# A change to a kernel

A Trainium2 kernel in raw Bass. Each change is traced through the code before it is run; then its result is given, and at the end why.

## The inputs

From the reference program:

~~~python
D_MODEL = 1024
BATCH = 1
SEQ = 1024
DEPTH = 2
DEC_BATCH = 8
DEC_SEQ = 8
PAST_LEN = 8192
PAGE_SIZE = 128
N_EVEN = (DEPTH + 1) // 2
N_ODD = DEPTH // 2
RET_HEADS = 4
RET_DK = D_MODEL // 16
RET_DV = D_MODEL // 8
RET_KEY = RET_HEADS * RET_DK
RET_VALUE = RET_HEADS * RET_DV
RET_CHUNK = 128
ROPE_BASE = 10000.0
LRU_WIDTH = D_MODEL // 2
LRU_BLOCKS = 8
LRU_BLOCK = LRU_WIDTH // LRU_BLOCKS
CONV_W = 4
LRU_C = 8.0
GLA_HEADS = 4
GLA_KEY = D_MODEL // 2
GLA_VALUE = D_MODEL
GLA_DK = GLA_KEY // GLA_HEADS
GLA_DV = GLA_VALUE // GLA_HEADS
GLA_RANK = 16
GLA_TAU = 16.0
GLA_CHUNK = 64
D_FF = 4 * D_MODEL
EPS = 1e-6
EVEN_IN = 2 * RET_KEY + 2 * RET_VALUE + 2 * LRU_WIDTH
EVEN_SPLITS = (RET_KEY, 2 * RET_KEY, 2 * RET_KEY + RET_VALUE, 2 * RET_KEY + 2 * RET_VALUE,
               2 * RET_KEY + 2 * RET_VALUE + LRU_WIDTH)
EVEN_MIX = RET_VALUE + LRU_WIDTH
ODD_IN = 2 * GLA_KEY + 2 * GLA_VALUE + GLA_RANK
kernel_name = 'hybrid_retention_rglru_gla_decode_step'
~~~

The reference program's inputs, by name, type and shape:

~~~text
x_prompt: float32 [1, 1024, 1024]
x_sample: float32 [8, 8, 1024]
state_ret: float32 [1, 8, 4, 64, 128]
state_lru: float32 [1, 8, 512]
state_conv: float32 [1, 8, 3, 512]
state_gla: float32 [1, 8, 4, 128, 256]
norm_mix: float32 [2, 1024]
norm_mlp: float32 [2, 1024]
norm_final: float32 [1024]
w_in_even: float32 [1, 1024, 2560]
w_out_even: float32 [1, 1024, 1024]
conv_w: float32 [1, 4, 512]
conv_b: float32 [1, 512]
lru_w_a: float32 [1, 8, 64, 64]
lru_b_a: float32 [1, 512]
lru_w_i: float32 [1, 8, 64, 64]
lru_b_i: float32 [1, 512]
lru_lambda: float32 [1, 512]
w_in_odd: float32 [1, 1024, 3088]
gla_w_gate2: float32 [1, 16, 512]
gla_b_gate: float32 [1, 512]
gla_norm: float32 [1, 256]
w_out_odd: float32 [1, 1024, 1024]
w_up: float32 [2, 1024, 4096]
w_down: float32 [2, 4096, 1024]
~~~

## The kernel

This version passes the check below. Parts that the changes do not touch are left out, as marked.

~~~python
from contextlib import ExitStack
import numpy as np
import concourse.bass as bass
from concourse import mybir
ALU = mybir.AluOpType
ACT = mybir.ActivationFunctionType
AX = mybir.AxisListType
F32 = mybir.dt.float32
F32R = mybir.dt.float32r
U32 = mybir.dt.uint32
P = 128
D = 1024
KT = D // P
SEQ = 1024
NS, LS = 8, 8
TS = NS * LS
# ... lines 17 to 22 left out
CHUNKS = [(c * CH, CH) for c in range(SEQ // CH)] + [(SEQ, TS)]
LAST = len(CHUNKS) - 1
RH, RDK, RDV = 4, 64, 128
# ... lines 26 to 67 left out
def second(n):
# ... lines 69 to 73 left out
def ms_bank(r, g):
    return MS_BANK[g] if r else 6
# ... lines 76 to 90 left out
G_OH = G_MASKS + TS + SLEVELS * TS // 2
G_RS = G_OH + NS
# ... lines 93 to 136 left out
def norm_bank(g, h):
    return 6 if (g, h) == (2, RH - 1) else NORM_BANK[h]
# ... lines 139 to 170 left out
def odd_schedule():
# ... lines 172 to 175 left out
    first = [part for turn in range(3) for part in prepare(0, turn)]
# ... lines 177 to 179 left out
    for h in range(GH):
        fill = fillers(h)
        for p, c in enumerate(ORDER):
# ... lines 183 to 205 left out
            if c == LAST:
# ... lines 207 to 236 left out
def build(nc, xT, ws, prm_in, csa, csg, cs_in, wla, wli, wg2_in, st_ret, st_lru, st_conv, st_gla,
          yT, retp_o, rets_o, lru_o, conv_o, glap_o, glas_o, x_spill):
    ctx = ExitStack()
    with ctx:
        def sb(name, shape, dt=F32):
            return ctx.enter_context(nc.sbuf_tensor(name, shape, dt))
        def freed(name, shape, dt=F32):
            with nc.sbuf_tensor(name, shape, dt) as t:
                return t
        def sem(name):
            return ctx.enter_context(nc.semaphore(name))
        X = sb("X", [P, 8, T])
        RA0 = freed("RA0", [P, 2, 8, T], F32R)
        GA = freed("GA", [P, 16, T])
        RA1 = sb("RA1", [P, 2, 8, T], F32R)
        EB = freed("EB", [P, 16, T])
        RB = sb("RB", [P, 2, 8, T], F32R)
        WR = sb("WR", [P, 2, 1024])
        WH = sb("WH", [P, 2, 1024], F32R)
        WL = sb("WL", [P, 2, 1024], F32R)
        WS = freed("WS", [P, 2, 768], F32R)
        CST = sb("CST", [P, 1536])
# ... lines 259 to 265 stand in the diff
        SMALL = sb("SMALL", [P, N_SMALL + T])
        EV = OD = SMALL[:, 0:N_SMALL]
        TR = SMALL[:, N_SMALL:N_SMALL + T]
        LW = TR[:, 0:1024].rearrange("p (w f n) -> p w f n", w=2, f=4)
# ... lines 270 to 278 left out
        KM = [w.rearrange("p (b d) -> p b d", b=2) for w in (EV[0:TS, 2648:3160], EV[0:TS, 768:1280])]
        SM = EV[:, 1024:1368]
        MIXED = [4, 5, 6, 7, 0, 1, 2, 3]
        PS = ctx.enter_context(nc.psum_tensor("PS", [P, 8, 512], F32))
# ... lines 283 to 308 left out
        consts_set = sem("consts_set")
# ... lines 310 to 325 left out
        gl_high, gl_ready, x0_ready, gn_sum = sem("gl_high"), sem("gl_ready"), sem("x0_ready"), sem("gn_sum")
# ... lines 327 to 331 left out
        gn_sq, gn_ms, gn_log, gn_rs, gn_done = sem("gn_sq"), sem("gn_ms"), sem("gn_log"), sem("gn_rs"), sem("gn_done")
# ... lines 333 to 349 left out
        def bank_free(n, g, o, two, after_two):
            if two and o == 1:
                return 6 * n + g + 1
            if second(n - 1) or apart(n) or apart(n - 1):
                return 6 * n - 12 + 2 * (g + 1)
            return 6 * n - 6 + (4 + g if after_two else 2 * (g + 1))
        def bank(n, g):
# ... lines 357 to 360 left out
            return 3 + g if second(n) or apart(n) else g
# ... lines 362 to 365 left out
        NB = EB[:, 0:2, :].rearrange("p a t -> p (a t)")[:, 0:RH * 384].rearrange("p (h n) -> p h n", h=RH)
# ... lines 367 to 372 left out
        gKM = GA[0:TS, 6, 0:NS * GDK].rearrange("p (b d) -> p b d", b=NS)
# ... lines 374 to 383 left out
        GDEC = OD[:, 2944:2960]
        gRT = [OD[:, 2560:2944], OD[:, 3072:3456]]
        rounded = RA1[:, :, :, :].rearrange("p a t n -> p (a t n)")[0:96, 7 * T + at[0]:]
        GLH, WGH = rounded[:, 0:T], rounded[:, T:T + GH * GDK]
# ... lines 388 to 393 stand in the diff
        gSP = lambda h: X[:, 2 * h, :]
        gB = lambda h: X[:, 2 * h + 1, :]
        RING = [3 * t + g for t in range(8) for g in range(3) if (t, g) not in ((6, 2), (7, 2))]
        def odd_dst(u, g):
# ... lines 398 to 415 left out
        def state(c, i=0, j=0):
            return {6: 14, 7: 15, LAST: 6 + 2 * i + j}.get(c, c)
# ... lines 418 to 428 left out
        def update(h, c, pair=0):
            return (2 * PAIRS + 4) * h + {6: 10, 7: 11, LAST: 6 + pair}.get(c, c)
# ... lines 431 to 444 left out
        def last_square(m, size):
            return SQ2[:, 416 * (m % 2):416 * (m % 2) + size]
        block = ctx.enter_context(nc.Block())
        @block.sync
        def _(sp):
# ... lines 450 to 457 left out
            sp.dma_start(CST[:, 0:N_CSA], csa).then_inc(csa_loaded, 16)
# ... lines 459 to 481 left out
        def _(pool):
            def parts(n, half, slot, first):
                pool.wait_ge(w_loaded[slot], 16 * half + 16)
                pool.wait_ge(gemm_done, 6 * n - 6)
                for q in range(QW):
                    nc.gpsimd.tensor_tensor(WH[:, slot, QC * q:QC * (q + 1)], WR[:, slot, QC * q:QC * (q + 1)],
                                            ZERO[:, 0:1].to_broadcast([P, QC]), ALU.add).then_inc(w_high, 1)
                for q in range(QW):
                    pool.wait_ge(w_high, QW * n + q + 1)
                    nc.gpsimd.tensor_tensor(WL[:, slot, QC * q:QC * (q + 1)], WR[:, slot, QC * q:QC * (q + 1)],
                                            WH[:, slot, QC * q:QC * (q + 1)].bitcast(F32), ALU.subtract).then_inc(w_split, 1)
            def low_part(n, slot):
                pool.wait_ge(w_high, QW * (n + 1))
                for q in range(QW):
                    nc.gpsimd.tensor_tensor(WL[:, slot, QC * q:QC * (q + 1)], WR[:, slot, QC * q:QC * (q + 1)],
                                            WH[:, slot, QC * q:QC * (q + 1)].bitcast(F32), ALU.subtract).then_inc(w_split, 1)
            def blocks(n, slot, sig):
# ... lines 499 to 506 left out
                nc.gpsimd.tensor_tensor(a22, a21, a22, ALU.add).then_inc(w_comb, 1)
                pool.wait_ge(w_comb, 4 * sig + 1)
                nc.gpsimd.tensor_tensor(a21, a11, a21, ALU.subtract).then_inc(w_comb, 1)
                pool.wait_ge(w_comb, 4 * sig + 2)
                nc.gpsimd.tensor_tensor(a11, a22, a11, ALU.subtract).then_inc(w_comb, 1)
                pool.wait_ge(w_comb, 4 * sig + 3)
                nc.gpsimd.tensor_tensor(a12, a12, a11, ALU.subtract).then_inc(w_comb, 1)
# ... lines 514 to 553 left out
            for j in range(4):
                n = N_STEPS - 4 + j
                pool.wait_ge(w_loaded[n % 2], 16 * (n // 2) + 16)
                nc.gpsimd.tensor_tensor(RB[:, 0, j, 0:1024], WR[:, n % 2, :], ZERO[:, 0:1].to_broadcast([P, 1024]),
                                        ALU.add).then_inc(w_high, QW)
                pool.wait_ge(w_high, QW * (n + 1))
                nc.gpsimd.tensor_tensor(RB[:, 1, j, 0:1024], WR[:, n % 2, :], RB[:, 0, j, 0:1024].bitcast(F32),
                                        ALU.subtract).then_inc(w_split, QW)
        @block.tensor
        def _(pe):
            def mm(out, lhsT, rhs, start, stop):
                return nc.tensor.matmul(out, lhsT, rhs, start=start, stop=stop, skip_group_check=True)
            def group(n, slot, g, src, tiles, w0, o=0, two=False, after_two=False, signal=2, part=None):
# ... lines 567 to 570 left out
                if not second(n) and not early(n, g) and part != 1:
# ... lines 572 to 574 left out
                for j, k in enumerate(tiles):
# ... lines 576 to 578 left out
                    mm(out, wh, hi, j == 0 and part != 1, False)
                    mm(out, wh, lo, False, False)
                    last = mm(out, wl, hi, False, j == len(tiles) - 1 and part != 0)
# ... lines 582 to 588 left out
            def first_step(n, src, f, norm=None, after_two=False, order=range(KT), between=None):
                slot = n % 2
                pe.wait_ge(w_split, QW * (n + 1))
                for at, k in enumerate(order):
# ... lines 593 to 596 left out
                    for g, (s, size) in enumerate(GROUPS):
# ... lines 598 to 607 left out
                        mm(out, wh, hi, at == 0, False)
                        mm(out, wh, lo, False, False)
                        last = mm(out, wl, hi, False, at == KT - 1)
                        if at == KT - 1:
                            last.then_inc(gemm_done, 2)
                if norm is not None:
# ... lines 614 to 620 stand in the diff
                pe.wait_ge(square_used, 7 * (r + 1))
                rms_group(0, r)
                if r:
                    rms_group(1, r)
# ... lines 625 to 627 left out
            def up_step(n, slot, j, free):
                pe.wait_ge(w_split, QW * (n + 1))
                for g, (s, size) in enumerate(GROUPS):
# ... lines 631 to 637 left out
                    for k in range(KT):
                        wh, wl = WH[:, slot, k * P:(k + 1) * P], WL[:, slot, k * P:(k + 1) * P]
                        hi, lo = RB[:, 0, k, s:s + size], RB[:, 1, k, s:s + size]
                        mm(out, wh, hi, k == 0, False)
                        mm(out, wh, lo, False, False)
                        last = mm(out, wl, hi, False, k == KT - 1)
                    last.then_inc(gemm_done, 2)
            def down_blocks(n, slot, j, layer, sig, made):
# ... lines 646 to 651 left out
                for name, slot_b, bank0, fresh in PRODUCTS:
# ... lines 653 to 674 left out
                    for half in range(2):
                        cols = slice(BN * half, BN * (half + 1))
                        out = PS[:, bank0 + half, 0:BN]
                        for k in range(2):
                            rows = slice(P * k, P * (k + 1))
                            hi, lo = BS[:, slot_b, 0, k, cols], BS[:, slot_b, 1, k, cols]
                            mm(out, wh[:, rows], hi, fresh and k == 0, False)
                            mm(out, wh[:, rows], lo, False, False)
                            last = mm(out, wl[:, rows], hi, False, k == 1)
# ... lines 684 to 687 left out
            def down_last(n, slot, j, layer):
                for o in range(2):
                    for g, (s, size) in enumerate(GROUPS):
# ... lines 691 to 699 left out
                        for q, k in enumerate(KORD):
                            cols = slice((4 * o + q) * P, (4 * o + q + 1) * P)
                            wh, wl = WH[:, slot, cols], WL[:, slot, cols]
                            hi, lo = H7[:, k, s:s + size], RAWR[:, k, s:s + size]
                            mm(out, wh, hi, q == 0, False)
                            mm(out, wh, lo, False, False)
                            last = mm(out, wl, hi, False, q == FCH - 1)
# ... lines 707 to 728 left out
            def last_down(n0):
                pe.wait_ge(a_low, 8)
                for g, (s, size) in enumerate(ENDS):
                    for m in range(KT):
# ... lines 733 to 742 left out
                        for i, k in enumerate(KORD):
                            at = (4 * (m % 2) + i) * P
                            wh, wl = RB[:, 0, m // 2, at:at + P], RB[:, 1, m // 2, at:at + P]
                            hi, lo = H7[:, k, s:s + size], RAWR[:, k, s:s + size]
                            mm(out, wh, hi, i == 0, False)
                            mm(out, wh, lo, False, False)
                            last = mm(out, wl, hi, False, i == FCH - 1)
# ... lines 750 to 753 left out
            def last_rms(g):
                s, size = ENDS[g]
                pe.wait_ge(square_used, 7 * 4 + 7 * (g + 1) - g // 2)
# ... lines 757 to 769 stand in the diff
                size = GROUPS[g][1]
                if h == 0:
                    pe.wait_ge(rn_sq, g + 1)
                    pe.wait_ge(kv_copied, 2 * before("RA", item))
                if h == 2:
# ... lines 775 to 781 stand in the diff
                kind = item[0]
                if kind in "GS":
                    u = item[1]
# ... lines 785 to 791 stand in the diff
                            half = range(KT // 2 * item[3], KT // 2 * (item[3] + 1))
                            group(u, u % 2, item[2], RA0, half, half[0], part=item[3])
                            continue
                        for g in (range(3) if kind == "G" else [item[2]]):
# ... lines 796 to 819 left out
                elif kind == "RA":
# ... lines 821 to 833 left out
                    if before("RCU", item):
                        pe.wait_ge(s_updated, state(LAST, PAIRS - 1, 0) + 1)
# ... lines 836 to 843 left out
                    for j in range(2):
                        out = PS[0:n, 5, 2 * n * j:2 * n * (j + 1)].rearrange("p (h t) -> p h t", h=2)
                        last = mm(out, KN[:, j, s:s + n], X[:, 2 * j:2 * j + 2, s:s + n], j == 0, j == 1)
# ... lines 847 to 889 left out
                elif kind == "RCU":
# ... lines 891 to 896 left out
                    else:
                        pe.wait_ge(s_updated, state(LAST, i, j) - RH + 1)
# ... lines 899 to 936 left out
            for item in odd:
# ... lines 938 to 964 left out
                elif kind == "A":
# ... lines 966 to 976 left out
                    if c == 7:
                        pe.wait_ge(gs_updated, update(h, LAST, PAIRS - 1) + 1)
# ... lines 979 to 987 left out
                elif kind == "A2":
                    h, c = item[1:]
                    score(h, c, range(SPLIT) if c < LAST else range(SLEVELS)).then_inc(gsc_done, 1)
                elif kind == "B":
# ... lines 992 to 1001 left out
                    if c == LAST:
                        for v in range(2):
                            mm(PS[:, 6, 128 * v:128 * v + TS], kvt[0:TS, 128 * (v + 1):128 * (v + 2)], gSCS[0:TS, :],
# ... lines 1005 to 1009 left out
                    if c:
                        for v in range(2):
                            mm(PS[:, 6, 128 * v:128 * (v + 1)], gST[:, 128 * v:128 * (v + 1)], gQD[e % 2][:, loc:loc + n],
                               v == 0, False)
                    for v in range(2):
                        last = mm(PS[:, 6, 128 * v:128 * (v + 1)], kvt[:, 128 * (v + 1):128 * (v + 2)], gSC[k % 2],
# ... lines 1016 to 1021 left out
                    mm(PS[:, 7, 0:256], kvt[:, 0:128], kvt[:, 128:384], True, True).then_inc(gu_done, 1)
                elif kind == "CO":
# ... lines 1024 to 1027 left out
                    for b in (2 * i, 2 * i + 1):
                        loc = SEQ - GROUPS[2][0] + LS * b
                        for v in range(2):
                            last = mm(PS[:, 6, 128 * v + LS * b:128 * v + LS * (b + 1)],
# ... lines 1032 to 1035 left out
                elif kind == "CU":
                    h, i = item[1:]
                    kvt = gKVT[place(h, LAST) % 2]
# ... lines 1039 to 1041 left out
                    if i == 1:
                        pe.wait_ge(gkv_copied, place(h, LAST) + 2)
                    else:
                        pe.wait_ge(gs_updated, update(h, LAST, max(i - 1, 0)))
                    for j in range(2):
                        last = mm(PS[:, CU_BANK[i], 256 * j:256 * (j + 1)], gKM[:, 2 * i + j, :], kvt[0:TS, 128:384], j == 0, j == 1)
                    last.then_inc(gu_done, 1)
                elif kind == "GNM":
                    h, g = item[1:]
                    size = GROUPS[g][1]
# ... lines 1052 to 1063 stand in the diff
                if m == 0:
                    first_step(n, RA1, 4, between=last_head_sum)
                else:
                    step(n, n % 2, RA1)
# ... lines 1068 to 1070 left out
        def _(act):
            count = [0]
            def link(ins):
                count[0] += 1
                ins.then_inc(act_step, 1)
                act.wait_ge(act_step, count[0])
# ... lines 1077 to 1088 left out
                A(dst[:, 0, k, :], X[:, k, :], ACT.Copy, scale=scale).then_inc(h_high, counts)
            def square(r, k, SQ):
                if k > 1:
                    act.wait_ge(square_used, 7 * r + k - 1)
# ... lines 1093 to 1099 stand in the diff
                logs()
                act.wait_ge(rs_log, 3 * (r + 1))
                for g in range(3):
                    A(RS[:, grp(g)], RS[:, grp(g)], ACT.Exp, scale=-0.5).then_inc(rs_ready, 1)
# ... lines 1104 to 1215 left out
            def last_log(g):
# ... lines 1217 to 1219 left out
                A(RS[:, end(g)], PS[:, 7, 0:size], ACT.Ln, bias=EPST[:, 0:1], scale=1.0 / D).then_inc(rs_log, 1)
            def last_exp(g):
                logs()
                act.wait_ge(rs_log, 3 * 4 + g + 1)
                A(RS[:, end(g)], RS[:, end(g)], ACT.Exp, scale=-0.5).then_inc(rs_ready, 1)
# ... lines 1225 to 1244 left out
            def first_square(k):
                A(RS[:, :] if k == 0 else EB[:, 8 + k, :], X[:, k, :], ACT.Square).then_inc(square_ready, 1)
# ... lines 1247 to 1257 left out
            A(LV[:, 2, :], LV[:, 1, :], ACT.Ln, bias=EPST[:, 1:2]).then_inc(lam_act, 1)
            for item in even:
# ... lines 1260 to 1333 left out
                elif kind == "RN1":
# ... lines 1335 to 1340 left out
                    A(NB[:, :, 0:size], X[:, 0:4, s:s + size], ACT.Square).then_inc(rn_sq, 1)
# ... lines 1342 to 1348 left out
                elif kind == "RN2":
# ... lines 1350 to 1352 left out
                    A(NB, NB, ACT.Exp, scale=-0.5).then_inc(rn_rs, 1)
# ... lines 1354 to 1365 left out
                elif kind == "RT":
                    logs()
                    act.wait_ge(rn_log, RH * 3)
                    for h in range(RH):
                        A(NB[:, h, 0:320], NB[:, h, 0:320], ACT.Exp, scale=-0.5).then_inc(rn_rs, 1)
# ... lines 1371 to 1383 left out
            act.dma_start(CST[:, 0:N_CSG], csg).then_inc(csg_loaded, 16)
# ... lines 1385 to 1388 left out
            for item in odd:
# ... lines 1390 to 1397 left out
                elif kind == "SPA":
# ... lines 1399 to 1404 left out
                    A(gB(h)[:, cols], gB(h)[:, cols], ACT.Ln, bias=EPST[:, 1:2]).then_inc(lg_soft, 1)
# ... lines 1406 to 1456 left out
                elif (kind == "B" and item[2] < LAST) or (kind == "CO" and item[2] == PAIRS - 1):
# ... lines 1458 to 1464 left out
                    if c == 6:
                        act.wait_ge(gs_updated, update(h, LAST, PAIRS - 1) + 1)
# ... lines 1467 to 1475 left out
                elif kind == "GNM":
# ... lines 1477 to 1479 left out
                    act.wait_ge(gn_ms, 3 * h + g + 1)
                    A(gSQ[:, 0:size], PS[:, 7, 0:size], ACT.Ln, bias=EPST[:, 0:1], scale=1.0 / GDV).then_inc(gn_log, 1)
                    logs()
                    act.wait_ge(gn_log, 3 * h + g + 1)
                    A(gSQ[:, 0:size], gSQ[:, 0:size], ACT.Exp, scale=-0.5).then_inc(gn_rs, 1)
# ... lines 1485 to 1491 left out
                elif kind in ("MIX", "MH"):
                    k = item[1]
                    if k == 0:
                        act.wait_ge(gsc_done, len(PLACES))
                        act.wait_ge(gkv_turned, len(PLACES))
                        act.wait_ge(gu_done, update(GH - 1, LAST, PAIRS - 1) + 1)
# ... lines 1498 to 1521 left out
        def _(dve):
# ... lines 1523 to 1529 left out
            def link(ins):
                step(ins)
                settle()
            def low(f, k, dst, gain, at=None, counts=1):
                dve.wait_ge(h_high, 8 * f + (k if at is None else at) + 1)
                hi = dst[:, 0, k, :].bitcast(F32)
                if gain is None:
                    V.tensor_tensor(dst[:, 1, k, :], X[:, k, :], hi, ALU.subtract).then_inc(h_low, 1)
                else:
                    V.scalar_tensor_tensor(dst[:, 1, k, :], X[:, k, :], prm(C_NORM + 8 * gain + k), hi,
                                           ALU.mult, ALU.subtract).then_inc(h_low, counts)
            def add_square(r, k, SQ):
# ... lines 1542 to 1546 left out
                V.tensor_tensor(RS[:, :], RS[:, :], SQ, ALU.add).then_inc(square_used, 1)
            def project(n, g, dst, norm):
# ... lines 1549 to 1551 left out
                V.tensor_tensor(dst, PS[:, bank(n, g), 0:size], RS[:, s:s + size], ALU.mult).then_inc(psum_free, 2)
            def outputs(n0, turn, f, gain, norm, at):
                for m in range(N_OUT):
                    dve.wait_ge(xr_loaded[m], 16 * (turn + 1))
                    for g, (s, size) in enumerate(GROUPS):
                        dve.wait_ge(gemm_done, 6 * (n0 + m) + 2 * (g + 1))
                        V.tensor_tensor(X[:, m, s:s + size], PS[:, bank(n0 + m, g), 0:size], EB[:, at(m), s:s + size],
                                        ALU.add).then_inc(psum_free, 2)
# ... lines 1560 to 1564 left out
            def mlp(n0, layer, f, gain, norm):
# ... lines 1566 to 1572 left out
                def combine(made, q):
                    made = made + 4 * q
                    first, second = RAW[:, 2 * q, :], RAW[:, 2 * q + 1, :]
# ... lines 1576 to 1581 left out
                    lower(slice(5, 7), pair_of(second)).then_inc(bs_low, 1)
                    dve.wait_ge(bs_low, made + 2)
                    V.tensor_tensor(b11, b12, b11, ALU.subtract).then_inc(bs_t, 1)
                    dve.wait_ge(bs_t, made + 1)
                    V.tensor_tensor(b12, b22, b12, ALU.subtract).then_inc(bs_t, 1)
                    dve.wait_ge(bs_t, made + 2)
                    V.tensor_tensor(b22, b22, b11, ALU.subtract).then_inc(bs_t, 1)
                    dve.wait_ge(bs_t, made + 3)
                    V.tensor_tensor(b21, b21, b22, ALU.subtract).then_inc(bs_t, 1)
                    dve.wait_ge(bs_high, made + 3)
                    lower(slice(1, 3), pair_of(first)).then_inc(bs_low, 1)
                    dve.wait_ge(bs_high, made + 4)
                    lower(slice(3, 5), pair_of(second)).then_inc(bs_low, 1)
                    dve.wait_ge(bs_low, made + 4)
                def block_low(k):
                    dve.wait_ge(a_high, 4 * layer + k + 1)
                    V.tensor_tensor(RAWR[:, k, :], RAW[:, k, :], H7[:, k, :].bitcast(F32), ALU.subtract).then_inc(a_low, 1)
# ... lines 1599 to 1633 left out
                def down(n, j):
                    for o in range(2):
                        for g, (s, size) in enumerate(GROUPS):
                            dve.wait_ge(gemm_done, 6 * n + 3 * o + g + 1)
                            x = X[:, 2 * j + o, s:s + size]
                            V.tensor_tensor(x, PS[:, LAST_BANK[o][g], 0:size], x, ALU.add).then_inc(psum_free, 1)
# ... lines 1640 to 1682 left out
            def end_s16(j):
                step(V.tensor_tensor(X[:, 2 * j, HT:T], X[:, 2 * j, HT:T], S16[:, j, :], ALU.add))
                both = pair_of(X[:, 2 * j + 1, :])
                step(V.tensor_tensor(both, both, S16[:, j, :].unsqueeze(1).to_broadcast([P, 2, HT]), ALU.add))
                settle()
            def last_add(g, m):
# ... lines 1689 to 1692 left out
                V.tensor_tensor(RS[:, end(g)], RS[:, end(g)], SQ2[:, 416 * (m % 2):416 * (m % 2) + size],
                                ALU.add).then_inc(square_used, 1)
            def scale_out(g, k):
                dve.wait_ge(rs_ready, 3 * 4 + g + 1)
                V.scalar_tensor_tensor(X[:, k, end(g)], X[:, k, end(g)], prm(C_NORM + 32 + k), RS[:, end(g)],
                                       ALU.mult, ALU.mult).then_inc(y_ready, 1)
            OUT_AT = [(0, 0, 0, 0, 0), (0, 2, 4, 6, 8), (0, 0, 1, 2, 3)]
            def last_down(n0):
                for g, (s, size) in enumerate(ENDS):
                    for m in range(KT):
# ... lines 1703 to 1709 left out
                        V.tensor_tensor(X[:, m, end(g)], PS[:, END_BANK[q % 7], 0:size], X[:, m, end(g)],
                                        ALU.add).then_inc(psum_free, 1)
# ... lines 1712 to 1719 left out
                        scale_out(g - 1, k)
                dve.wait_ge(rs_ready, 3 * 4 + 3)
                for k0, k1 in ((0, 3), (3, KT - 1)):
                    dve.wait_ge(y_scaled, k1)
# ... lines 1724 to 1732 stand in the diff
                if k > 1:
                    dve.wait_ge(square_used, k - 1)
                V.tensor_tensor(RS[:, :], RS[:, :], EB[:, 8 + k, :], ALU.add).then_inc(square_used, 1)
            dve.wait_ge(w_high, QW)
            V.tensor_tensor(WL[:, 0, :], WR[:, 0, :], WH[:, 0, :].bitcast(F32), ALU.subtract).then_inc(w_split, QW)
            for g in range(3):
                dve.wait_ge(h0_high, g + 1)
                V.scalar_tensor_tensor(RA0[:, 1, 0, grp(g)], X[:, 0, grp(g)], prm(C_NORM), RA0[:, 0, 0, grp(g)].bitcast(F32),
                                       ALU.mult, ALU.subtract).then_inc(h0_low, 1)
# ... lines 1742 to 1745 left out
            V.tensor_tensor(WL[:, 1, :], WR[:, 1, :], WH[:, 1, :].bitcast(F32), ALU.subtract).then_inc(w_split, QW)
            for k in range(1, KT):
                first_add(k)
            def decay_rates():
                dve.wait_ge(lam_act, 1)
                lam, e, logw = PRM[:, C_LAM:C_LAM + LT], LV[:, 1, :], LV[:, 2, :]
                link(V.tensor_scalar(LV[:, 3, :], e, 1.0, None, ALU.add))
                link(V.tensor_scalar(LV[:, 3, :], LV[:, 3, :], -1.0, None, ALU.add))
                link(V.tensor_scalar(LV[:, 4, :], LV[:, 3, :], 0.0, None, ALU.is_equal))
                link(V.tensor_tensor(LV[:, 3, :], LV[:, 3, :], LV[:, 4, :], ALU.add))
                link(V.reciprocal(LV[:, 5, :], LV[:, 3, :]))
                link(V.tensor_tensor(LV[:, 6, :], logw, e, ALU.mult))
                link(V.tensor_tensor(LV[:, 6, :], LV[:, 6, :], LV[:, 5, :], ALU.mult))
                link(V.tensor_tensor(LV[:, 4, :], LV[:, 4, :], e, ALU.mult))
                link(V.tensor_tensor(LV[:, 6, :], LV[:, 6, :], LV[:, 4, :], ALU.add))
                link(V.tensor_scalar(LV[:, 7, :], lam, -1.0, 0.0, ALU.mult, ALU.max))
                link(V.tensor_tensor(LV[:, 7, :], LV[:, 7, :], LV[:, 6, :], ALU.add))
                link(V.tensor_scalar(LV[:, 8, :], LV[:, 7, :], 8.0, None, ALU.mult))
# ... lines 1764 to 1766 left out
            def times_table(out, in_, col, cols):
                step(V.tensor_tensor(by_chunk(out), by_chunk(in_),
                                     CST[:, col:col + CH].unsqueeze(1).to_broadcast([P, LAST, CH]), ALU.mult))
                step(V.tensor_tensor(out[:, SEQ:T], in_[:, SEQ:T], CST[:, cols:cols + TS], ALU.mult))
            def mask_scores(c):
                k = EORDER.index(c)
                s, n = CHUNKS[c]
                col = A_MASK if c < LAST else A_MASKS
# ... lines 1775 to 1777 left out
                V.tensor_tensor(SC[k % 2][0:n, 0:RH * n], PS[0:n, 5, 0:RH * n], CST[0:n, col:col + RH * n],
                                ALU.mult).then_inc(sc_masked, 1)
            def mask_keys(i):
                kv = KVT[EORDER.index(LAST) % 2]
                V.tensor_tensor(KM[i % 2], kv[0:TS, 0:256].unsqueeze(1).to_broadcast([TS, 2, 256]),
                                CST[0:TS, A_OH + 2 * i:A_OH + 2 * i + 2].unsqueeze(2).to_broadcast([TS, 2, 256]),
                                ALU.mult).then_inc(km_built, 1)
            def early_low(h):
                dve.wait_ge(early_high, h + 1)
                step(V.tensor_tensor(RA1[:, 1, h, 0:768], X[:, h, 0:768], RA1[:, 0, h, 0:768].bitcast(F32), ALU.subtract))
            def late_low(h):
                dve.wait_ge(h_high, 8 + 4 + h + 1)
                last = V.tensor_tensor(RA1[:, 1, h, 768:T], X[:, h, 768:T], RA1[:, 0, h, 768:T].bitcast(F32), ALU.subtract)
                settle()
                last.then_inc(h_low, 1)
            for item in even:
# ... lines 1794 to 1829 left out
                elif kind == "L1":
# ... lines 1831 to 1835 left out
                    V.scalar_tensor_tensor(X[:, f, :], EB[:, 12 + f, :], 1.0, X[:, f, :], ALU.add, ALU.mult).then_inc(l1_dve, 1)
# ... lines 1837 to 1852 left out
                elif kind == "ROPE":
                    w = item[1]
                    first, second = EB[:, 2 * w, :], EB[:, 2 * w + 1, :]
# ... lines 1856 to 1934 left out
                elif kind == "RT":
# ... lines 1936 to 1938 left out
                    def late_norm(h):
                        x = X[:, h, grp(2)]
                        dve.wait_ge(rn_rs, 2 + h + 1)
                        V.tensor_tensor(x, x, NB[:, h, 0:320], ALU.mult).then_inc(mix_done, 1)
# ... lines 1943 to 1968 left out
            for item in odd:
                kind = item[0]
                if kind == "S" and item[3:] != (0,):
# ... lines 1972 to 1982 left out
                    elif UNITS[u][0] == "q":
# ... lines 1984 to 1986 left out
                        V.scalar_tensor_tensor(odd_dst(u, g), PS[:, bank(n, g), 0:size], float(GDK) ** -0.5, RS[:, s:s + size],
# ... lines 1988 to 1990 left out
                elif kind == "GL":
                    dve.wait_ge(gl_high, 2)
                    for out, of in ((WGH[64:96, :], WG2[64:96, :]), (GLH[32:64, :], GLR[32:64, :])):
                        V.tensor_tensor(out, of, out.bitcast(F32), ALU.subtract).then_inc(gl_ready, 1)
                elif kind == "L":
# ... lines 1996 to 2000 left out
                    V.tensor_scalar(gSP(h)[:, s:s + size], PS[:, lg_bank(i), 0:size], prm(C_BG + h), -1.0, ALU.add,
                                    ALU.mult).then_inc(lg_read, 1)
                elif kind == "SPD":
                    h, g0, g1 = item[1:]
                    cols = slice(GROUPS[g0][0], GROUPS[g1 - 1][0] + GROUPS[g1 - 1][1])
                    dve.wait_ge(lg_soft, nth("SPA", *item[1:]))
# ... lines 2007 to 2013 stand in the diff
                        if c < 3 * g1 - 1:
                            step(last)
                    settle()
                    last.then_inc(b_ready, 1)
                    dve.wait_ge(b_ready, nth(*item))
                elif kind == "KD":
# ... lines 2020 to 2025 left out
                    def to_last(a, b, n):
                        w = gB(h)[:, s + a:s + b].rearrange("p (c n) -> p c n", n=n)
                        return V.tensor_tensor(gKD[e % 2][:, a:b].rearrange("p (c n) -> p c n", n=n), w,
                                               w[:, :, n - 1:n].to_broadcast([P, (b - a) // n, n]), ALU.subtract)
# ... lines 2030 to 2035 left out
                elif kind == "X":
# ... lines 2037 to 2043 left out
                    mid = w[:, :, (1 << v) - 1:1 << v].to_broadcast([P, n // (2 << v), 2 << v])
                    V.tensor_tensor(gLV[e % 2][:, v, 0:n].rearrange("p (b n) -> p b n", n=2 << v), w, mid,
                                    ALU.subtract).then_inc(d_ready, 1)
# ... lines 2047 to 2076 left out
                elif kind == "A2":
# ... lines 2078 to 2080 left out
                    levels, col = (FINE, G_MASK) if c < LAST else (SLEVELS, G_MASKS)
# ... lines 2082 to 2086 left out
                    scores = gSCS[0:n, :] if c == LAST else gSC[k % 2]
                    keep = CST[:, :].bitcast(U32)
                    link(V.copy_predicated(scores, keep[0:n, col:col + n], flat[0:n, 0:n]))
                    for v in range(levels):
                        at = n + n // 2 * v
                        by_block = lambda w: w.rearrange("p (b n) -> p b n", n=1 << v)
                        last = V.copy_predicated(halves(scores, v)[1], by_block(keep[0:n, col + at:col + at + n // 2]),
                                                 by_block(flat[0:n, at:at + n // 2]))
                        if v < levels - 1:
                            link(last)
                    settle()
                    last.then_inc(gsc_masked, 1)
                    if c == LAST:
                        kvt = gKVT[k % 2]
                        dve.wait_ge(gkv_copied, k + 1)
                        V.tensor_tensor(gKM, kvt[0:TS, 0:GDK].unsqueeze(1).to_broadcast([TS, NS, GDK]),
                                        CST[0:TS, G_OH:G_OH + NS].unsqueeze(2).to_broadcast([TS, NS, GDK]),
                                        ALU.mult).then_inc(gkm_built, 1)
                elif kind == "B" and item[2] < LAST:
# ... lines 2106 to 2112 left out
                    else:
                        dve.wait_ge(gs_updated, u)
                        V.scalar_tensor_tensor(gST, gST, GDEC[:, c:c + 1], PS[:, 7, 0:256],
                                               ALU.mult, ALU.add).then_inc(gs_updated, 1)
                elif kind == "CU":
                    h, i = item[1:]
                    dve.wait_ge(gu_done, update(h, LAST, i) + 1)
                    for j in range(2):
                        b = 2 * i + j
                        last = V.scalar_tensor_tensor(gSB[:, b, :], gSB[:, b, :], GDEC[:, 8 + b:9 + b],
                                                      PS[:, CU_BANK[i], 256 * j:256 * (j + 1)], ALU.mult, ALU.add)
# ... lines 2124 to 2126 left out
                    last.then_inc(gs_updated, 1)
                elif kind == "GN1":
                    h, g = item[1:]
                    if (h, g) == (GH - 1, 2):
# ... lines 2131 to 2137 stand in the diff
                    if (h, g) == (GH - 1, 2):
                        dve.wait_ge(gmix_done, 24)
                    for v in range(2):
                        x = X[:, 2 * h + v, grp(g)]
                        last = V.scalar_tensor_tensor(x, x, prm(C_GN + v), gSQ[:, 0:GROUPS[g][1]], ALU.mult, ALU.mult)
# ... lines 2143 to 2155 left out
                elif kind == "MEL":
                    k = item[1]
                    dve.wait_ge(early_high, RH + k - 5)
                    step(V.tensor_tensor(RA1[:, 1, k, 0:768], X[:, k, 0:768], RA1[:, 0, k, 0:768].bitcast(F32), ALU.subtract))
                elif kind == "MT":
# ... lines 2161 to 2166 left out
                    V.tensor_tensor(RA1[:, 1, k, 768:T], X[:, k, 768:T], RA1[:, 0, k, 768:T].bitcast(F32),
                                    ALU.subtract).then_inc(h_low, 1)
# ... lines 2169 to 2178 left out
def constants():
# ... lines 2180 to 2187 left out
    ts = np.arange(TS)
# ... lines 2189 to 2191 left out
    for h in range(RH):
# ... lines 2193 to 2195 left out
        a[0:TS, A_MASKS + TS * h:A_MASKS + TS * (h + 1)] = scale * np.exp(-(ts % LS + 1)[:, None] * lg[h]) * same
    a[:, A_DQ:A_DQ + CH] = np.exp((i + 1)[None] * lg_part)
    a[:, A_DQS:A_DQS + TS] = np.exp((ts % LS + 1)[None] * lg_part)
# ... lines 2199 to 2224 left out
def weight_stream(w_in_even, w_out_even, w_in_odd, w_out_odd, w_up, w_down):
# ... lines 2226 to 2244 left out
    first = {"q": lambda h: 128 * h, "k": lambda h: 512 + 128 * h, "v": lambda h, e: 1024 + 256 * h + 128 * e,
# ... lines 2246 to 2296 left out
~~~

## The check

Each version is built for the chip and then run in the instruction-level simulator with its race detector on. The run must end, and the outputs must be finite and agree with the reference within bounds. A version can fail by a data race, a semaphore race, a deadlock, NaN or inf, wrong values, a read of memory that it has not written, or a refusal by the build. The simulator fills memory that was never written with NaN and refuses most reads of bytes that still belong to an earlier tile. The race detector takes semaphore waits and drains, with what follows from them, as order. Queue order serves between TensorE's matmuls and transposes, except in the row-tile case below; on another engine it does not order a compute instruction's write after an earlier compute instruction's read, whatever the distance. It also counts as data races, when nothing orders them, two engines on one PSUM bank and 32-partition quadrant, reads included; two matmuls from different row tiles of one tiling mode into one bank and quadrant; and two Pool instructions in which different Q7 cores both read or both write the same 16 partitions, the cores being counted from each operand's start partition. A wait on an engine's compute instruction covers its earlier compute instructions. Most reads of SBUF or PSUM bytes last written under another tensor's name are refused, padding included.

## Change 1, to the kernel above

~~~diff
--- before.py
+++ after.py
@@ -259,7 +259,8 @@
         RS = sb("RS", [P, T])
         FEW = sb("FEW", [P, N_PRM + 4])
         PRM, ZERO, EPST = FEW[:, 0:N_PRM], FEW[:, N_PRM:N_PRM + 2], FEW[:, N_PRM + 2:]
-        ONES = sb("ONES", [P, P])
+        ONES = sb("ONES", [P, P], F32R)
+        ONE = ONES[:, :].bitcast(F32)
         N_SMALL = 3456
         RAWR = freed("RAWR", [P, 4, T], F32R)
         RAW = freed("RAW", [P, 4, T])
@@ -388,6 +389,7 @@
         WG2 = OD[0:96, 0:512]
         gKVT = [OD[:, 1024:1408], OD[:, 1408:1792]]
         gSQ = OD[:, 1792:2560]
+        gSQR = RAWR[:, :, :].rearrange("p k t -> p (k t)")[:, 1792:2560]
         gSC = [MK[:, 0:CH], MK[:, CH:2 * CH]]
         gSCS = MK[:, 2 * CH:2 * CH + TS]
         gRE = [MK[:, 320:640], MK[:, 640:960]]
@@ -614,7 +616,7 @@
                     rms(norm)
             def rms_group(g, r):
                 s, size = GROUPS[g]
-                nc.tensor.matmul(PS[:, ms_bank(r, g), 0:size], ONES[:, :], RS[:, s:s + size],
+                nc.tensor.matmul(PS[:, ms_bank(r, g), 0:size], ONE, RS[:, s:s + size],
                                  start=True, stop=True).then_inc(ms_done, 1)
             def rms(r):
                 pe.wait_ge(consts_set, 2)
@@ -757,13 +759,13 @@
                 if g:
                     pe.wait_ge(rs_log, 3 * 4 + g)
                 if g < 2:
-                    nc.tensor.matmul(PS[:, 7, 0:size], ONES[:, :], RS[:, s:s + size],
+                    nc.tensor.matmul(PS[:, 7, 0:size], ONE, RS[:, s:s + size],
                                      start=True, stop=True).then_inc(ms_done, 1)
                 else:
-                    nc.tensor.matmul(PS[:, 7, 0:size], ONES[:, :], RS[:, s:s + size], start=True, stop=False,
+                    nc.tensor.matmul(PS[:, 7, 0:size], ONE, RS[:, s:s + size], start=True, stop=False,
                                      skip_group_check=True)
                     pe.wait_ge(square_ready, 8 * 4 + KT * 3)
-                    nc.tensor.matmul(PS[:, 7, 0:size], ONES[:, :], last_square(KT - 1, size), start=False, stop=True,
+                    nc.tensor.matmul(PS[:, 7, 0:size], ONE, last_square(KT - 1, size), start=False, stop=True,
                                      skip_group_check=True).then_inc(ms_done, 1)
             def head_sum(item):
                 g, h = item[1:]
@@ -775,7 +777,7 @@
                     pe.wait_ge(sc_masked, before("RA", item))
                 if h == 3 and g < 2:
                     pe.wait_ge(s_updated, states_before(item))
-                nc.tensor.matmul(PS[:, norm_bank(g, h), 0:size], ONES[:, :], NB[:, h, 0:size],
+                nc.tensor.matmul(PS[:, norm_bank(g, h), 0:size], ONE, NB[:, h, 0:size],
                                  start=True, stop=True).then_inc(rn_ms, 1)
             ident = CST[:, A_ID:A_ID + P]
             for item in even:
@@ -785,7 +787,7 @@
                     if u == 0:
                         pe.wait_ge(consts_set, 1)
                         for _ in range(16):
-                            nc.tensor.matmul(PS[:, 7, 0:P], ONES[:, :], ONES[:, :], start=True, stop=True)
+                            nc.tensor.matmul(PS[:, 7, 0:P], ONE, ONE, start=True, stop=True)
                         first_step(0, RA0, 0)
                     else:
                         if len(item) == 4:
@@ -1052,12 +1054,13 @@
                     if (h, g) != (GH - 1, 2):
                         pe.wait_ge(gn_sum, 3 * h + g + 1)
                         pe.wait_ge(gs_updated, update(h, LAST, PAIRS - 2) + 1 if g == 1 else updates_before(item))
-                        nc.tensor.matmul(PS[:, 7, 0:size], ONES[:, :], gSQ[:, 0:size], start=True, stop=True).then_inc(gn_ms, 1)
+                        mm(PS[:, 7, 0:size], ONES[:, :], gSQR[:, 384:384 + size], True, False)
+                        mm(PS[:, 7, 0:size], ONES[:, :], gSQR[:, 0:size], False, True).then_inc(gn_ms, 1)
             def last_head_sum():
                 pe.wait_ge(gn_sq, 3 * GH)
                 pe.wait_ge(gs_updated, update(GH - 1, 7) + 1)
                 for v in range(2):
-                    last = nc.tensor.matmul(PS[:, 7, 0:320], ONES[:, :], gSQ[:, 384 * v:384 * v + 320], start=v == 0, stop=v == 1)
+                    last = nc.tensor.matmul(PS[:, 7, 0:320], ONE, gSQ[:, 384 * v:384 * v + 320], start=v == 0, stop=v == 1)
                 last.then_inc(gn_ms, 1)
             for m in range(N_OUT):
                 n = B_ODD_OUT + m
@@ -1093,7 +1096,7 @@
                 A(RS[:, :] if k == 0 else SQ, X[:, k, :], ACT.Square).then_inc(square_ready, 1)
             def rstd(r):
                 other(ACT.Ln)
-                act.wait_ge(consts_set, 2)
+                act.wait_ge(consts_set, 3)
                 for g, (s, size) in enumerate(GROUPS):
                     act.wait_ge(ms_done, 3 * r + g + 1)
                     A(RS[:, s:s + size], PS[:, ms_bank(r, g), 0:size], ACT.Ln, bias=EPST[:, 0:1], scale=1.0 / D).then_inc(rs_log, 1)
@@ -1724,9 +1727,9 @@
                     V.tensor_tensor(X[:, k0:k1, end(2)], X[:, k0:k1, end(2)],
                                     RS[:, end(2)].unsqueeze(1).to_broadcast([P, k1 - k0, ENDS[2][1]]), ALU.mult).then_inc(y_ready, k1 - k0)
                 scale_out(2, KT - 1)
-            V.memset(ONES[:, :], 1.0).then_inc(consts_set, 1)
+            link(V.memset(EPST[:, 1:2], 1.0))
+            V.tensor_scalar(ONES[:, :], EPST[:, 1:2].to_broadcast([P, P]), 0.0, None, ALU.add).then_inc(consts_set, 2)
             V.memset(EPST[:, 0:1], EPS).then_inc(consts_set, 1)
-            V.memset(EPST[:, 1:2], 1.0).then_inc(consts_set, 1)
             V.memset(LW[:, :, :, :], 0.0).then_inc(lw_zero, 1)
             def first_add(k):
                 dve.wait_ge(square_ready, k + 1)
@@ -2007,7 +2010,7 @@
                     link(V.scalar_tensor_tensor(gSP(h)[:, cols], gSP(h)[:, cols], 0.0, gB(h)[:, cols], ALU.max, ALU.add))
                     for c in range(3 * g0, 3 * g1):
                         s, n = CHUNKS[c]
-                        keep = ONES[:, 0:n] if c < LAST else CST[:, G_RS:G_RS + TS]
+                        keep = ONE[:, 0:n] if c < LAST else CST[:, G_RS:G_RS + TS]
                         if c == LAST:
                             dve.wait_ge(csg_loaded, 16)
                         last = V.tensor_tensor_scan(gB(h)[:, s:s + n], keep, gSP(h)[:, s:s + n], 0.0, ALU.mult, ALU.add)
@@ -2131,7 +2134,10 @@
                         continue
                     size = GROUPS[g][1]
                     dve.wait_ge(gn_sq, 3 * h + g + 1)
-                    V.tensor_tensor(gSQ[:, 0:size], gSQ[:, 0:size], gSQ[:, 384:384 + size], ALU.add).then_inc(gn_sum, 1)
+                    first, second = gSQ[:, 0:size], gSQ[:, 384:384 + size]
+                    link(V.tensor_tensor(first, first, second, ALU.add))
+                    link(V.tensor_scalar(gSQR[:, 384:384 + size], first, 0.0, None, ALU.add))
+                    V.tensor_tensor(gSQR[:, 0:size], first, gSQR[:, 384:384 + size].bitcast(F32), ALU.subtract).then_inc(gn_sum, 1)
                 elif kind == "GN2":
                     h, g = item[1:]
                     dve.wait_ge(gn_rs, 3 * h + g + 1)
~~~

### Trace

1. Hunks in order.
- a. `ONES` becomes `F32R`, `[P, P]`; new name `ONE` is its `bitcast(F32)` view.
- b. New name `gSQR`: columns 1792:2560 of `RAWR` (freed tensor, `F32R`, `[P, 4, T]` flattened).
- c. `rms_group`, `last_rms` (three matmuls), `head_sum` and the 16 warm-up matmuls take `ONE` in place of `ONES[:, :]`. Banks unchanged.
- d. PE "GNM": one fp32 matmul becomes two accumulating `F32R` matmuls into `PS[:, 7, 0:size]`, reading `gSQR[:, 384:384+size]` and `gSQR[:, 0:size]`; `gn_ms` +1 on the second.
- e. `last_head_sum` takes `ONE`.
- f. `rstd` waits `consts_set >= 3` instead of 2.
- g. DVE constants: `EPST[:, 1:2]` memset under `link`, then `ONES` written by `tensor_scalar` (+2), then `EPST[:, 0:1]` (+1).
- h. "SPD" scan reads `ONE[:, 0:n]`.
- i. DVE "GN1": the add is linked, then a high part goes to `gSQR[:, 384:]` and a low part to `gSQR[:, 0:]`; `gn_sum` +1 on the last.

2. `consts_set` counts. Before: 1 (`ONES`), 2 (`EPST[:, 0:1]`), 3 (`EPST[:, 1:2]`). After: 2 (`ONES`), 3 (`EPST[:, 0:1]`). PE `wait_ge(consts_set, 1)` and `wait_ge(consts_set, 2)` are both met only by the +2 that follows the `ONES` write. `rstd` needs `EPST[:, 0:1]` and now waits for 3. `EPST[:, 1:2]` is written before either increment, so any wait on `consts_set` covers it. Can a wait for 1 be met by different increments? Both increments come from the DVE and the +1 follows the +2 in its queue. Other `consts_set` waits may sit in left-out lines. The total stays 3, so no printed wait starves.

3. The `ONES` write. `link(V.memset(EPST[:, 1:2], 1.0))` settles before the `tensor_scalar` reads that column, which closes the same-engine read-after-write. The value is 1.0 + 0.0, exact in either type. The output is `F32R` written by the DVE, as in `V.tensor_tensor(RAWR[:, k, :], ...)`. A memset straight into `F32R` was avoided. `ONE` is a bitcast of the same tensor handle, so reads stay under the name `ONES`. Size is unchanged at 512 bytes per partition.

4. fp32 matmuls and the scan reading `ONE`. Operand types are fp32 with fp32, as before; the bytes were produced as rounded values under the same tensor. An F32 read of `F32R` bytes already appears on DVE and Pool (`WH[...].bitcast(F32)`). No new dependency arises here.

5. Where does `gSQR` lie? The lines are:
`RAWR = freed("RAWR", [P, 4, T], F32R)`, `RAW = freed("RAW", [P, 4, T])`, `SMALL = sb("SMALL", [P, N_SMALL + T])`.
`freed` allocates and releases at once, so the next allocation can take the same bytes. The same idiom gives `RA0`/`GA`/`RA1` and `EB`/`RB`. With T = SEQ + TS = 1088, `RAWR` spans 4·1088 = 4352 four-byte elements and `SMALL` spans 3456 + 1088 = 4544. The allocator is not printed, but the slice `1792:2560` repeats `gSQ = OD[:, 1792:2560]` with `OD = SMALL[:, 0:N_SMALL]`. If the three share a start, `gSQR` is the same bytes as `gSQ` under the name `RAWR`. In any placement 2560 ≤ 4352, so the slice is in bounds.

6. GN1 by hand, h = 0, g = 0, size 384 (groups 384, 384, 320, from `0:768` and `0:320`).
- ACT has written squares to `gSQ[:, 0:384]` and `gSQ[:, 384:768]` under `SMALL` (lines left out); the DVE waits `gn_sq >= 1`.
- Instruction 1: `first = first + second`, reads and writes under `SMALL`, linked.
- Instruction 2: reads `first` (`SMALL`, last written as `SMALL`), writes `gSQR[:, 384:768]` under `RAWR`, over `second`. The link orders it after instruction 1's read of `second`.
- Instruction 3: reads `first` (still last written as `SMALL`) and `gSQR[:, 384:768].bitcast(F32)` (last written as `RAWR`, linked), writes `gSQR[:, 0:384]` under `RAWR`, in place over `first`, same addresses element for element. Then `gn_sum` = 1.
Every read so far is under the name of its last writer.

7. PE GNM, same trip. `pe.wait_ge(gn_sum, 1)` covers instruction 3 and the earlier DVE ones. Both moving operands are `gSQR`, written as `RAWR` by instructions 2 and 3. Stationary `ONES[:, :]` is `F32R`, matching the `wh, hi` pairs in kind. First matmul `start=True`, second `start=False, stop=True`, same bank 7, same 384 columns: the Trainium skill page "PSUM — Partial Sum Buffer" states that the first matmul clears the written-bits and later ones add where the bit is set, so the sum is ones·high + ones·low. `gn_ms` still rises once per trip. Bank 7 guards (`gs_updated`) precede both matmuls unchanged.

8. Is a name crossed after PE? ACT waits `gn_ms >= 1`, then `A(gSQ[:, 0:size], PS[:, 7, 0:size], ACT.Ln, ...)` writes `gSQ[:, 0:384]` under `SMALL`. That write follows both PE reads through `gn_ms`, attached to the second matmul; queue order serves between the two matmuls. `Exp` then reads `gSQ[:, 0:size]`, last written by `Ln` as `SMALL`. GN2 reads the same range after `gn_rs`. Both reads find the right name.

9. The upper half, `gSQ[:, 384:384+size]`, is left under `RAWR` and is newly read by PE. Who touches it next? The next squares from ACT rewrite it as `SMALL`. Those lines are left out. ACT's own `wait_ge(gn_ms, 3h+g+1)` covers the PE read for everything ACT issues afterwards, and the lower half cannot be rewritten before the same trip's `Ln`/`Exp`/GN2, so squares for the next trip come after it, provided both halves are squared at the same point.

10. Middle trip h = 1, g = 2, size 320: waits `gn_sq >= 6`, `gn_sum >= 6`. Reads cover columns 0:320 and 384:704, freshly squared. Columns 320:384 and 704:768 are not read. Next trip h = 2, g = 0 reads 0:384 and 384:768, each rewritten in full by its squares; 704:768 was last `RAWR` from g = 1 and is written as `SMALL` before the read. Last DVE trip h = 3, g = 1 gives `gn_sum` = 11. For (3, 2), GN1 continues early and `last_head_sum` reads `gSQ[:, 384v:384v+320]` after `gn_sq >= 12`, written by ACT as `SMALL`.

11. Later use of `RAWR` in the MLP: `block_low` writes `RAWR[:, k, :]` before `down_last` and `last_down` read it after `a_low`; nothing reads the GN leftovers on printed lines.

12. Values. High is the rounded sum of squares, low the remainder, rounded again; their total keeps the precision of the scheme used for the large GEMMs, with an exact stationary of ones.

13. Weighing. No printed line gives a certain fault. Open risks: a builder check on mixed `F32R`/F32 use, and left-out waits on `consts_set` or on the squares. The riskiest new access is PE reading `gSQR[:, 384:384+size]`, closed by `pe.wait_ge(gn_sum, 3 * h + g + 1)` before it and `act.wait_ge(gn_ms, 3 * h + g + 1)` after it. The version is expected to pass.

Verdict before the run: it passes the check (chance of passing: 72 in 100).

### Result

The version passed the check. It also gave the right result on a Trainium2 chip.

## Why change 1 passed

A near version read memory that it had not written, or went out of bounds:

~~~text
RuntimeError: Attempt to read data for sbuf tensor ONES (id: 20) accessed memory that's potentially conflicting with
  - ONESR (line 244, 
~~~

From that version to this one (the hunks that bear on the fault; 6 others are left out):

~~~diff
--- before.py
+++ after.py
@@ -260,6 +260,6 @@
         FEW = sb("FEW", [P, N_PRM + 4])
         PRM, ZERO, EPST = FEW[:, 0:N_PRM], FEW[:, N_PRM:N_PRM + 2], FEW[:, N_PRM + 2:]
-        ONESR = freed("ONESR", [P, P], F32R)
-        ONES = sb("ONES", [P, P])
+        ONES = sb("ONES", [P, P], F32R)
+        ONE = ONES[:, :].bitcast(F32)
         N_SMALL = 3456
         RAWR = freed("RAWR", [P, 4, T], F32R)
@@ -788,5 +788,5 @@
                         pe.wait_ge(consts_set, 1)
                         for _ in range(16):
-                            nc.tensor.matmul(PS[:, 7, 0:P], ONES[:, :], ONES[:, :], start=True, stop=True)
+                            nc.tensor.matmul(PS[:, 7, 0:P], ONE, ONE, start=True, stop=True)
                         first_step(0, RA0, 0)
                     else:
@@ -1728,8 +1728,7 @@
                                     RS[:, end(2)].unsqueeze(1).to_broadcast([P, k1 - k0, ENDS[2][1]]), ALU.mult).then_inc(y_ready, k1 - k0)
                 scale_out(2, KT - 1)
-            link(V.memset(ONES[:, :], 1.0))
-            V.tensor_scalar(ONESR[:, :], ONES[:, :], 0.0, None, ALU.add).then_inc(consts_set, 1)
+            link(V.memset(EPST[:, 1:2], 1.0))
+            V.tensor_scalar(ONES[:, :], EPST[:, 1:2].to_broadcast([P, P]), 0.0, None, ALU.add).then_inc(consts_set, 2)
             V.memset(EPST[:, 0:1], EPS).then_inc(consts_set, 1)
-            V.memset(EPST[:, 1:2], 1.0).then_inc(consts_set, 1)
             V.memset(LW[:, :, :, :], 0.0).then_inc(lw_zero, 1)
             def first_add(k):
@@ -2139,5 +2138,5 @@
                     link(V.tensor_tensor(first, first, second, ALU.add))
                     link(V.tensor_scalar(gSQR[:, 384:384 + size], first, 0.0, None, ALU.add))
-                    V.tensor_tensor(gSQR[:, 0:size], first, second, ALU.subtract).then_inc(gn_sum, 1)
+                    V.tensor_tensor(gSQR[:, 0:size], first, gSQR[:, 384:384 + size].bitcast(F32), ALU.subtract).then_inc(gn_sum, 1)
                 elif kind == "GN2":
                     h, g = item[1:]
~~~

The exposed place was the matrix of ones, now needed both as `F32R` and as fp32. The deciding rule comes from the check and its message, not from the Trainium skill: most reads of bytes last written under another tensor's name are refused.

The near version declared `ONESR = freed("ONESR", [P, P], F32R)` just before `ONES = sb("ONES", [P, P])`, so two names covered the same bytes. After the memset, `V.tensor_scalar(ONESR[:, :], ONES[:, :], ...)` wrote them last as `ONESR`. The message names that pair of tensors but not the reader, which is likely the warm-up `matmul(PS[:, 7, 0:P], ONES[:, :], ONES[:, :], ...)` behind `consts_set >= 1`. That matmul was safe in the original kernel, where only the memset wrote those bytes, as `ONES`.

This version keeps one tensor: `ONES = sb("ONES", [P, P], F32R)` with `ONE = ONES[:, :].bitcast(F32)`, filled from `EPST[:, 1:2]`, so writer and readers share a name.

The near version likely held a second crossing (not run alone): its subtract read `second` under `SMALL` after `gSQR[:, 384:384 + size]` was written under `RAWR`. This version reads `gSQR[:, 384:384 + size].bitcast(F32)`. The near version on a chip: not run.

The trace in hindsight. Step 3 decided it: "`ONE` is a bitcast of the same tensor handle, so reads stay under the name `ONES`". Step 6 closed the same risk for `gSQR`. Step 13 ranked the PE read of `gSQR` as riskiest, whereas the near version broke on `ONES`. Step 5 guessed that a `freed` tensor shares bytes with the next allocation; the message confirms this for `ONESR` and `ONES` only. Steps 6 and 10 inferred the group sizes. Steps 9 and 11 rested on left-out lines: ACT's squares, and a wait on `a_low` for `down_last`. The pass settles step 13's doubts on mixed `F32R` and fp32 use, on other `consts_set` waits and on the squares.

To carry over. When a change needs the same SBUF bytes in two dtypes, check for every read which tensor name wrote those bytes last. A `bitcast` view keeps the name, while a `freed` tensor over the same bytes is a second name, and where one name wrote the bytes last, most reads under the other are refused until they are rewritten under it.
